# A change to a kernel

A Trainium2 kernel in Tile. Each change is traced through the code before it is run; then its result is given, and at the end why.

## The inputs

From the reference program:

~~~python
D_MODEL = 1024
BATCH = 1
SEQ = 2048
DEPTH = 1
DEC_BATCH = 1
DEC_SEQ = 512
PAST_LEN = 128
GRID_W = 64
D_MIX = D_MODEL
N_MIXERS = 4
GROUP_W = D_MIX // N_MIXERS
HEAD_DIM = 64
GROUP_HEADS = GROUP_W // HEAD_DIM
EPS = 1e-6
SGU_CHUNK = 128
DN_HEADS = GROUP_HEADS
DN_DK = HEAD_DIM
DN_DV = HEAD_DIM
DN_CHUNK = 64
CONV_K = 5
DN_CONV_CH = DN_HEADS * (2 * DN_DK + DN_DV)
ATT_HEADS = GROUP_HEADS
ATT_KV_HEADS = 2
ATT_QBLOCK = 128
ROPE_THETA = 10000.0
ROPE_AXIS_DIM = HEAD_DIM // 2
ROPE_FREQS = ROPE_AXIS_DIM // 2
POOL_WINDOWS = (2, 4, 8, 16)
POOL_GROUP = GROUP_W // len(POOL_WINDOWS)
IN_WIDTHS = (
    GROUP_W, GROUP_W, GROUP_W,
    DN_HEADS * DN_DK, DN_HEADS * DN_DK, DN_HEADS * DN_DV,
    DN_HEADS * DN_DV, 2 * DN_HEADS, 2 * DN_HEADS,
    ATT_HEADS * HEAD_DIM, ATT_KV_HEADS * HEAD_DIM,
    ATT_KV_HEADS * HEAD_DIM, ATT_HEADS * HEAD_DIM,
    GROUP_W, GROUP_W,
)
IN_COLS = sum(IN_WIDTHS)
kernel_name = "hybrid_parallel_group_encoder"
~~~

The reference program's inputs, by name, type and shape:

~~~text
x_prompt: float32 [1, 2048, 1024]
x_sample: float32 [1, 512, 1024]
norm_w: float32 [1, 1024]
w_in: float32 [1, 1024, 3088]
sgu_w: float32 [1, 4, 128, 128]
sgu_b: float32 [1, 4, 128]
conv_w: float32 [1, 5, 768]
a_log: float32 [1, 2, 4]
dt_bias: float32 [1, 2, 4]
dn_norm_w: float32 [1, 64]
q_norm_w: float32 [1, 64]
k_norm_w: float32 [1, 64]
pool_w: float32 [1, 4, 64, 64]
pool_scale: float32 [1, 256]
w_out: float32 [1, 1024, 1024]
~~~

## The kernel

This version passes the check below. Parts that the changes do not touch are left out, as marked.

~~~python
from contextlib import ExitStack
import concourse.bass as bass
import concourse.tile as tile
from concourse import mybir
from concourse._compat import with_exitstack
F32 = mybir.dt.float32
F16 = mybir.dt.float16
I32 = mybir.dt.int32
AF = mybir.ActivationFunctionType
ALU = mybir.AluOpType
AX = mybir.AxisListType
PSUM = bass.MemoryType.PSUM
DRAM = bass.MemoryType.DRAM
WS = 256.0
IWS = 1.0 / WS
MS = 1.0 / 16.0
EPS = 1e-6
KSC = 16.0
SSC = 8.0
DSC = 16.0
KNOW = False
EARLY = 4
MAGIC = float(0x5F3759DF)
class Trunk:
    BANKS = dict(A=("a0", "a1"), B=("b0", "b1"), C=("c",), D=("d0", "d1"), E=("e",),
                 S=("a0", "a1", "b1"), O=("b0",), M=("c", "d1", "d0"), X=("e",), P=("a0", "a1", "e"),
                 B0=("b0", "b1", "c", "e"), S0=("a0", "a1"), M0=("c", "b1"), X0=("e",),
                 M2=("c", "d1"), X1=("e", "d0"), X2=("e", "d0", "a0", "a1", "b1", "c"), S2=("a0", "a1", "b1"))
    def __init__(self, tc, NP, NS, ins, outs):
        self.tc, self.nc = tc, tc.nc
        self.I, self.O = ins, outs
        self.turn, self.pools = {}, []
        self.NP, self.NS = NP, NS
        self.T = NP + NS
        self.NB, self.NT = self.T // 512, self.T // 128
        self.seqs = [(0, NP), (NP, NS)]
        self.first = {s // 512 for s, n in self.seqs}
        self.last = {(s + n) // 512 - 1 for s, n in self.seqs}
    def rsqrt_pool(self, pool, y, x, shape, tag):
        G, V = self.nc.gpsimd, self.nc.vector
        t = pool.tile(shape, F32, tag=tag + "_t", name=tag + "_t", bufs=2)
        V.tensor_scalar(y.bitcast(I32), x.bitcast(I32), -0.5, MAGIC, op0=ALU.mult, op1=ALU.add)
        for _ in range(3):
            G.tensor_tensor(t, y, y, op=ALU.mult)
            G.tensor_tensor(t, t, x, op=ALU.mult)
            G.tensor_scalar(t, t, -0.5, 1.5, op0=ALU.mult, op1=ALU.add)
            G.tensor_tensor(y, t, y, op=ALU.mult)
    def rsqrt(self, pool, y, x, shape, tag):
        V = self.nc.vector
        t = pool.tile(shape, F32, tag=tag + "_t", name=tag + "_t", bufs=2)
        V.tensor_scalar(y.bitcast(I32), x.bitcast(I32), -0.5, MAGIC, op0=ALU.mult, op1=ALU.add)
        for _ in range(3):
            V.tensor_tensor(t, y, y, op=ALU.mult)
            V.scalar_tensor_tensor(t, t, -0.5, x, op0=ALU.mult, op1=ALU.mult)
            V.scalar_tensor_tensor(y, t, 1.5, y, op0=ALU.add, op1=ALU.mult)
    def pool(self, ctx, name, bufs=1, side="left"):
        p = ctx.enter_context(self.tc.tile_pool(name=name, bufs=bufs, side=side, reuse_waits="tile"))
        self.pools.append((name, p))
        return p
    def split3(self, parts, x, V=None):
        V = V or self.nc.vector
        for i, p in enumerate(parts):
            V.tensor_copy(p, x)
            if i < 2:
                V.tensor_tensor(x, x, p, op=ALU.subtract)
    def bank(self, tag, shape, name):
        g = self.BANKS[tag]
        self.turn[tag] = self.turn.get(tag, -1) + 1
        return self.ps.tile(shape, F32, tag=g[self.turn[tag] % len(g)], name=name, bufs=1)
    def split_w(self, pool, src, cols, tag, stage=None):
        nc = self.nc
        t = pool.tile([128, 2, 8, cols], F16, tag=tag, name=tag)
        for c in range(0, cols, 128):
            n = min(128, cols - c)
            w = self.stage() if stage is None else stage
            nc.sync.dma_start(w[:, :, :n], src[:, c:c + n].rearrange("(k p) c -> p k c", p=128))
            self.split_w_sb(t[:, :, :, c:c + n], w[:, :, :n])
        return t
    def stage(self):
        return self.st.tile([128, 8, 128], F32, tag="wst", name="wst")
    def split_w_sb(self, t, w):
        nc = self.nc
        nc.scalar.activation(t[:, 0], w, AF.Copy, scale=WS)
        nc.vector.scalar_tensor_tensor(t[:, 1], w, WS, t[:, 0], op0=ALU.mult, op1=ALU.subtract)
    def mm_fm(self, ps, w, x):
        pe = self.nc.tensor
        n = 0
        for k in range(8):
            for a, b in ((0, 0), (1, 0), (0, 1)):
                xk = x[k][:, b, :] if isinstance(x, list) else x[:, b, k, :]
                pe.matmul(ps, w[:, a, k, :], xk, start=n == 0, stop=n == 23)
                n += 1
    def consts(self, ctx):
        tc, nc, I = self.tc, self.nc, self.I
        self.cp = cp = self.pool(ctx, "const")
        self.nw = cp.tile([128, 8], F32, name="nw")
        self.ident = cp.tile([128, 128], F32, name="ident")
        self.ps = ctx.enter_context(tc.tile_pool(name="psum", bufs=1, space=PSUM))
        self.dram = ctx.enter_context(tc.tile_pool(name="dram", bufs=1, space=DRAM))
        NB, NT = self.NB, self.NT
        d = self.dram
        self.XS = [d.tile([128, 2, 8, 512], F16, name=f"xs{b}") for b in range(NB)]
        self.KX = [d.tile([4, 3, 64, 4, 2, 128], F16, name=f"kx{b}") for b in range(NB)]
        self.KV = [d.tile([4, 128, 512], F32, name=f"kv{b}") for b in range(NB)]
        self.MIX = [[d.tile([128, 2, 512], F16, name=f"mix{b}_{f}") for f in range(8)] for b in range(NB)]
        self.DG = [d.tile([128, 1024], F32, name=f"dg{b}") for b in range(NB)]
        self.XL = [d.tile([128, 1024], F32, name=f"xl{b}") for b in range(NB)]
        self.OD = [d.tile([128, 4, 256], F32, name=f"od{b}") for b in range(NB)]
        self.AT = [[d.tile([128, 2, 512], F16, name=f"at{t}_{i}") for i in range(2)] for t in range(NT)]
        self.SZ = [[d.tile([128, 512], F32, name=f"sz{b}_{f}") for f in range(4)] for b in range(NB)]
        self.QS = [d.tile([2, 4, 64, 512], F16, name=f"qs{b}") for b in range(NB)]
        self.KS = [d.tile([2, 2, 64, 512], F16, name=f"ks{b}") for b in range(NB)]
        self.TT = [[d.tile([128, 2, 512], F16, name=f"tt{t}_{i}") for i in range(2)] for t in range(NT)]
        self.DIF = [[d.tile([128, 512], F32, name=f"dif{b}_{f}") for f in range(2)] for b in range(NB)]
        self.MXD = [[d.tile([128, 512], F32, name=f"mxd{b}_{f}") for f in range(2)] for b in range(NB)]
        self.VT = [d.tile([128, 4, 260], F16, name=f"vt{b}") for b in range(NB)]
        self.LCJ = cp.tile([128, NT, 8], F32, name="lcj")
        self.C16 = cp.tile([128, NT, 3, 8], F16, name="c16")
        self.EG = [cp.tile([128, NT, 4], F32, name=f"eg{i}") for i in range(2)]
        self.NEG = [cp.tile([128, NT, 4], F32, name=f"neg{i}") for i in range(2)]
        self.KDS = [cp.tile([128, NT, 4], F32, name=f"kds{i}") for i in range(2)]
        self.EGT = cp.tile([128, NT, 8], F32, name="egt")
        self.RQK = cp.tile([128, NT, 8], F32, name="rqk")
    def load(self, name, shape, src=None, pool=None):
        t = (pool or self.cp).tile(shape, F32, tag=name, name=name)
        self.nc.sync.dma_start(t, self.I[name] if src is None else src)
        return t
    def late_consts(self, p):
        nc, I, cp = self.nc, self.I, self.cp
        load = lambda name, shape: self.load(name, shape, None, p)
        self.convw = load("convw", [128, 6, 5])
        self.ones2 = load("ones2", [128, 2])
        self.mg = [load("mgf", [128, 128]), load("mgb", [128, 128])]
        self.lg = [load("lgf", [128, 128]), load("lgb", [128, 128])]
        self.neg = []
        for i, n in enumerate(("negf", "negb")):
            t = cp.tile([128, 128], F16, tag=n + "h", name=n)
            nc.gpsimd.dma_start(t, I[n])
            self.neg.append(t)
        self.id16 = cp.tile([128, 128], F16, name="id16")
        nc.vector.tensor_copy(self.id16, self.ident)
        self.dnw = cp.tile([128, 1], F32, name="dnw")
        for i in range(2):
            nc.sync.dma_start(self.dnw[i * 64:i * 64 + 64, :], I["dn_norm_w"].rearrange("(p o) -> p o", o=1))
        self.mc = [load("mcf", [128, 128]), load("mcb", [128, 128])]
        self.sel = cp.tile([24, 8], F16, name="sel")
        nc.gpsimd.dma_start(self.sel, I["sel"])
    def phase1(self):
        tc, nc, I = self.tc, self.nc, self.I
        V, A, G, PE = nc.vector, nc.scalar, nc.gpsimd, nc.tensor
        NB = self.NB
        with ExitStack() as ctx:
            P = lambda n, b: self.pool(ctx, n, b, "right")
            xp, ho, sp, rp = P("x1", 5), P("h1o", 1), P("s1", 2), P("raw", 2)
            wp, he, ep, gp = P("w1", 1), P("h1e", 1), P("e1", 2), P("gt", 1)
            W, C = {}, {}
            def get_w(c, stage=None):
                if c not in W:
                    if c == "tm":
                        W[c] = self.split_w(wp, I["wtm"], 400, "wtm")
                    else:
                        W[c] = self.split_w(wp, I["wg1"][:, c * 128:(c + 1) * 128], 128, f"w1_{c}", stage)
                return W[c]
            def sgu_consts():
                C["w"] = sgu = wp.tile([128, 4, 128], F32, name="sgu")
                nc.sync.dma_start(sgu, I["sguT"])
                C["b"] = sgb = wp.tile([128, 2, 128], F32, name="sgb")
                for h in range(4):
                    nc.sync.dma_start(sgb[(h % 2) * 64:(h % 2) * 64 + 64, h // 2, :],
                                      I["sgu_b"][h:h + 1, :].to_broadcast([64, 128]))
            raws, sums = {}, {}
            def row_sums(b):
                ss = sums[b] = sp.tile([128, 4], F32, tag="ssx", name="ssx")
                for tt in range(4):
                    t0 = b * 512 + tt * 128
                    xm = sp.tile([128, 1024], F32, tag="xm", name="xm")
                    nc.sync.dma_start(xm, I["x"][t0:t0 + 128, :])
                    A.activation(xm, xm, AF.Square, accum_out=ss[:, tt:tt + 1])
            def load_x(b):
                xt = []
                def load_xt(k):
                    if b == 0 and k > 4:
                        xk = ep.tile([128, 512], F32, tag="cv", name="xt") if k < 7 else \
                            ep.tile([128, 512], F32, tag="sq", name="xt", bufs=1)
                    else:
                        xk = xp.tile([128, 512], F32, tag="xt", name="xt")
                    nc.sync.dma_start(xk, I["xT"][k * 128:(k + 1) * 128, b * 512:(b + 1) * 512])
                    xt.append(xk)
                if b == 0:
                    r0 = rp.tile([128, 6, 516], F32, tag="raw", name="sq0")
                    x0 = rp.tile([128, 6, 516], F32, tag="raw", name="sq1")
# ... lines 192 to 208 left out
                    ss = sp.tile([128, 4], F32, tag="ss0", name="ss0")
# ... lines 210 to 217 left out
                r = sp.tile([128, 4], F32, tag="rx", name="rx")
# ... lines 219 to 223 left out
                xs = (ho if b % 2 else he).tile([128, 2, 8, 512], F16, tag="xs", name="xs")
                for k in range(8):
# ... lines 226 to 228 left out
                    if k == 3:
                        C["stt"], C["act"] = stt.ins, act.ins
                    (V if b == 0 and k % 2 else G).tensor_tensor(xs[:, 1, k, :], xt[k], xs[:, 0, k, :], op=ALU.subtract)
                nc.sync.dma_start(self.XS[b], xs)
                return xs
            def conv(b):
                raw = raws[b]
                sq_ps = self.bank("C", [128, 4, 8], "ssps")
                vs, keys = [], []
                for ct in range(6):
                    cv = ep.tile([128, 512], F32, tag="cv", name="cv")
                    V.tensor_scalar(cv, raw[:, ct, 0:512], self.convw[:, ct, 0:1], None, op0=ALU.mult)
                    for i in range(1, 5):
                        V.scalar_tensor_tensor(cv, raw[:, ct, i:i + 512], self.convw[:, ct, i:i + 1], cv,
                                               op0=ALU.mult, op1=ALU.add)
                    if ct < 4:
                        s, pair = 1 - ct // 2, ct % 2
                        dst = cv if s else ep.tile([128, 512], F32, tag=f"k{pair}", name="k", bufs=1)
                        A.activation(dst, cv, AF.Silu)
                        if not s:
                            keys.append(dst)
                        hl = ep.tile([128, 2, 512], F16, tag="hl", name="hl")
                        A.activation(hl[:, 0], dst, AF.Copy, scale=KSC)
                        V.scalar_tensor_tensor(hl[:, 1], dst, KSC, hl[:, 0], op0=ALU.mult, op1=ALU.subtract)
                        for par in range(2):
                            rows = slice(par * 64, par * 64 + 64)
                            for p in range(3):
                                nc.sync.dma_start(self.KX[b][:, p, :, par * 2 + pair, s, :].rearrange("t d f -> d t f"),
                                                  hl[rows, p % 2].rearrange("d (t f) -> d t f", t=4))
                        sq = ep.tile([128, 512], F32, tag="sq", name="sq", bufs=1)
                        A.activation(sq, dst, AF.Square)
                        for tt in range(4):
                            PE.matmul(sq_ps[:, tt, s * 4 + pair:s * 4 + pair + 3:2], sq[:, tt * 128:(tt + 1) * 128],
                                      self.ones2, start=True, stop=True)
                    else:
                        v = ep.tile([128, 512], F32, tag=f"v{ct}", name="v", bufs=1)
                        C["silu"] = A.activation(v, cv, AF.Silu).ins
                        vs.append(v)
                x8 = ep.tile([128, 4, 8], F32, tag="x8", name="x8")
                V.tensor_scalar(x8, sq_ps, EPS, None, op0=ALU.add)
                r8 = self.RQK[:, b * 4:b * 4 + 4, :]
                self.rsqrt(ep, r8, x8, [128, 4, 8], "r8")
                vsc = ep.tile([128, 4, 4], F32, tag="vsc", name="vsc")
                V.tensor_tensor(vsc, x8[:, :, 0:4], r8[:, :, 0:4], op=ALU.mult)
                V.tensor_scalar(r8[:, :, 4:8], r8[:, :, 4:8], 0.125, None, op0=ALU.mult)
                for tt in range(4):
                    kv = ep.tile([128, 2, 4, 64], F32, tag="kv", name="kv")
                    tp = self.bank("B", [128, 2, 2, 2, 64], "tp")
                    for pr in range(2):
                        PE.transpose(tp[:, 0, pr].rearrange("p a d -> p (a d)"), keys[pr][:, tt * 128:(tt + 1) * 128], self.ident)
                    for pr in range(2):
                        PE.transpose(tp[:, 1, pr].rearrange("p a d -> p (a d)"),
                                     vs[pr][:, tt * 128:(tt + 1) * 128], self.ident)
                    A.activation(kv[:, 0].rearrange("p (a b) d -> p a b d", a=2),
                                 tp[:, 0].rearrange("p b a d -> p a b d"), AF.Copy)
                    V.tensor_tensor(kv[:, 1].rearrange("p (a b) d -> p a b d", a=2),
                                    tp[:, 1].rearrange("p b a d -> p a b d"),
                                    vsc[:, tt, :].rearrange("p (a b) -> p a b", a=2).unsqueeze(3).to_broadcast([128, 2, 2, 64]),
                                    op=ALU.mult)
                    nc.sync.dma_start(self.KV[b][tt], kv.rearrange("p s h d -> p (s h d)"))
            def qkv(b, xs):
                raw = rp.tile([128, 6, 516], F32, tag="raw", name="raw")
                raws[b] = raw
                for ct in range(6):
                    acc = self.bank("P", [128, 512], "acc")
                    self.mm_fm(acc, get_w(ct), xs)
                    A.activation(raw[:, ct, 2:514], acc, AF.Copy, scale=IWS)
                if b in self.first:
                    G.memset(raw[:, :, 0:2], 0.0)
                else:
                    G.tensor_copy(raw[:, :, 0:2], raws[b - 1][:, :, 512:514])
                    G.tensor_copy(raws[b - 1][:, :, 514:516], raw[:, :, 2:4])
                    conv(b - 1)
                if b in self.last:
                    G.memset(raw[:, :, 514:516], 0.0)
                    with tc.issue_after(C["exp"]) if "exp" in C else ExitStack():
                        conv(b)
            def tmajor(b, xs):
                w = get_w("tm")
                av = ep.tile([128, 4, 256], F32, tag="av", name="av", bufs=1)
                vt = ep.tile([128, 4, 2, 130], F16, tag="vt", name="vt", bufs=1)
# ... lines 310 to 327 left out
                sq = sp.tile([128, 16, 64], F32, tag="xm", name="sqa")
                A.activation(sq.rearrange("p a d -> p (a d)"), av.rearrange("p a d -> p (a d)"), AF.Square)
                s4 = ep.tile([128, 16], F32, tag="s4", name="s4")
                V.tensor_reduce(s4, sq, axis=AX.X, op=ALU.add)
                V.tensor_scalar(s4, s4, 1.0 / 64.0, EPS, op0=ALU.mult, op1=ALU.add)
                r4 = ep.tile([128, 16], F32, tag="r4", name="r4")
# ... lines 334 to 337 left out
            def sgu_mix(b, av):
                for ft in range(2):
                    mx = self.bank("D", [128, 4, 128], "mx")
                    for tt in range(4):
                        for hh in range(2):
                            h = 2 * ft + hh
                            PE.matmul(mx[hh * 64:(hh + 1) * 64, tt, :], av[:, tt, h * 64:(h + 1) * 64],
                                      C["w"][:, h, :], start=True, stop=True)
                    t1 = ep.tile([128, 4, 128], F32, tag="sq", name="t1", bufs=1)
                    V.tensor_tensor(t1, mx, C["b"][:, ft:ft + 1, :].to_broadcast([128, 4, 128]), op=ALU.add)
                    nc.sync.dma_start(self.MXD[b][ft], t1.rearrange("p t i -> p (t i)"))
            self.BA = gp.tile([128, self.NT, 16], F32, name="ba")
            self.ones = gp.tile([128, 128], F32, name="ones")
# ... lines 351 to 353 left out
            early = ho.tile([128, 2, 8, 512], F16, tag="xs", name="early").bitcast(F32).rearrange(
# ... lines 355 to 377 left out
    def gates(self, p, t0, t1):
        tc, nc, I = self.tc, self.nc, self.I
        V, A, G, PE = nc.vector, nc.scalar, nc.gpsimd, nc.tensor
# ... lines 381 to 383 left out
        T = lambda name, shape: p.tile(shape, F32, tag=name, name=name)
# ... lines 385 to 392 left out
        V.tensor_scalar(b, b, 1.0, None, op0=ALU.add)
# ... lines 394 to 396 left out
        V.tensor_tensor(xa, al, bc(dt), op=ALU.add)
        V.scalar_tensor_tensor(e, xa, -1.0, xa, op0=ALU.mult, op1=ALU.min)
        A.activation(e, e, AF.Exp)
        V.tensor_scalar(u, e, 1.0, None, op0=ALU.add)
        A.activation(l, u, AF.Ln)
        V.scalar_tensor_tensor(u, u, -1.0, e, op0=ALU.add, op1=ALU.subtract)
        V.tensor_tensor(l, l, u, op=ALU.subtract)
        V.scalar_tensor_tensor(l, xa, 0.0, l, op0=ALU.max, op1=ALU.add)
# ... lines 405 to 408 left out
        V.tensor_tensor(rk2, rk, rk, op=ALU.mult)
# ... lines 410 to 435 left out
    SRC = ("bz0", "bz1", "QA", "QB", "C", "D", "cz0", "cz1", "dz0", "dz1", "au0", "au1", "az0", "az1")
    def fold(self):
        nc, I, G, PE, A = self.nc, self.I, self.nc.gpsimd, self.nc.tensor, self.nc.scalar
        self.late = []
        self.W2, self.folded, self.nw2 = {}, {}, 0
        bd = self.wp.tile([128, 2, 128], F32, name="bd")
        G.memset(bd, 0.0)
        for g in range(4):
            r = slice((g % 2) * 64, (g % 2) * 64 + 64)
            nc.sync.dma_start(bd[r, g // 2, r], I["pool_w"][g])
        self.bd = bd
    def weights(self, *names):
        nc, I, PE, A = self.nc, self.I, self.nc.tensor, self.nc.scalar
# ... lines 449 to 455 left out
        for n in names:
            self.W2[n] = self.wp.tile([128, 2, 8, 128], F16, tag=f"w2_{self.nw2 % 6}", name="w2")
            self.nw2 += 1
            w = self.stage()
            if n in fold:
# ... lines 461 to 474 left out
    def phase2(self, names, ep, shared, after=None):
        tc, nc, I = self.tc, self.nc, self.I
        V, A, G, PE = nc.vector, nc.scalar, nc.gpsimd, nc.tensor
        NB, W = self.NB, self.W2
        second = "QA" not in names
        tags = "A" if shared else "X"
        if not second:
            wp = self.wp
            qw = wp.tile([128, 4], F32, name="qw")
# ... lines 484 to 486 left out
            pedge = wp.tile([128, 2, 2, 8], F32, name="pedge")
            nc.sync.dma_start(pedge, I["pedge"])
            pinv = wp.tile([128, 2], F32, name="pinv")
            nc.sync.dma_start(pinv, I["pinv"])
            rexp, blk = [], wp.tile([128, 8], F32, name="blk")
            nc.sync.dma_start(blk, I["blk"])
            for h in (4, 2):
                rexp.append(wp.tile([3 * h, 128], F16, name=f"rexp{h}"))
                nc.gpsimd.dma_start(rexp[-1], I[f"rexp{h}"])
            self.psc = wp.tile([128, 2], F32, name="psc")
            nc.sync.dma_start(self.psc, I["pool_scale"].rearrange("(f p) -> p f", p=128))
        def tmp(name, bufs=4):
            return ep.tile([128, 528], F32, tag="tmp", name=name, bufs=bufs)
        def tmp512(name):
            return tmp(name, 4)[:, 0:512]
        pools = {}
        def gate(n, xs, dst, tags):
            acc = self.bank(tags, [128, 512], "accz")
            self.mm_fm(acc, W[n], xs)
            A.activation(dst, acc, AF.Tanh, scale=0.5 * IWS)
            V.scalar_tensor_tensor(dst, dst, 1.0, acc, op0=ALU.add, op1=ALU.mult)
        def norm_sums(sq, h):
            sb = self.bank("A", [128, 512], "ssp")
            for tt in range(4):
                PE.matmul(sb[:, tt * h:tt * h + h], sq[:, tt * 128:tt * 128 + 128], blk[:, 0:4] if h == 4 else blk[:, 4:6],
                          start=True, stop=True)
            s = ep.tile([128, 4, h], F32, tag=f"s{h}", name="s")
            V.tensor_scalar(s.rearrange("p t h -> p (t h)"), sb[:, 0:4 * h], 1.0 / 64.0, EPS, op0=ALU.mult, op1=ALU.add)
            r = ep.tile([128, 4, h], F32, tag=f"r{h}", name="r")
            self.rsqrt_pool(ep, r, s, [128, 4, h], f"r{h}")
            r16 = ep.tile([128, 4, 3, h], F16, tag=f"r16{h}", name="r16")
            self.split3([r16[:, :, i, :] for i in range(3)], r, G)
            return r16
        def norm_turn(r16, h):
            sb = self.bank("A", [128, 512], "turned")
            for tt in range(4):
                PE.matmul(sb[0:3 * h, tt * 128:tt * 128 + 128], r16[:, tt].rearrange("p i h -> p (i h)"), self.id16,
                          start=True, stop=True)
            rt = ep.tile([12, 512], F16, tag="rt16", name="rt16", bufs=1)
            A.activation(rt[0:3 * h], sb[0:3 * h, :], AF.Copy)
            return rt
        def norm_spread(rt, h):
            rb = self.bank("A", [128, 512], "rb")
            PE.matmul(rb, rexp[0 if h == 4 else 1], rt[0:3 * h], start=True, stop=True)
            return rb
# ... lines 532 to 537 left out
                def add(o, i, r, a, c, w):
                    n = 512 + 2 * w
                    j = 8 - w
                    G.tensor_tensor(o[r, j:j + n], i[r, j - a:j - a + n], i[r, j + c:j + c + n], op=ALU.add)
# ... lines 542 to 560 left out
        def store_qk(dst, s):
            if s.shape[2] == 2:
                for half in range(2):
                    for hl in range(2):
                        nc.sync.dma_start(dst[hl, :, half * 32:half * 32 + 32, :], s[:, hl, half, :])
            else:
                for half in range(2):
                    for hl in range(2):
                        nc.sync.dma_start(dst[hl, :, half * 32:half * 32 + 32, :], s[half * 64:half * 64 + 64, hl, 0, :])
        def rope_q(b, a, c, cs):
# ... lines 571 to 577 left out
            s = ep.tile([128, 2, 2, 512], F16, tag="qk16", name="q16", bufs=1)
# ... lines 579 to 582 left out
        def finish_k(b, kt, ks, rt, cs):
            with tc.high_priority(offset=4000000):
                rb = norm_spread(rt, 2)
                V.scalar_tensor_tensor(kt, kt, qw[:, 2:3], rb, op0=ALU.mult, op1=ALU.mult)
                V.scalar_tensor_tensor(ks, ks, qw[:, 3:4], rb, op0=ALU.mult, op1=ALU.mult)
            G.tensor_tensor(kt, kt, cs[:, 0], op=ALU.mult)
            G.tensor_tensor(ks, ks, cs[:, 1], op=ALU.mult)
            G.tensor_tensor(kt, kt, ks, op=ALU.add)
            s = ep.tile([128, 2, 2, 512], F16, tag="qk16", name="k16", bufs=1)[:, :, 0:1]
            A.activation(s[:, 0, 0], kt, AF.Copy)
            G.tensor_tensor(s[:, 1, 0], kt, s[:, 0, 0], op=ALU.subtract)
            store_qk(self.KS[b], s)
        late = self.late
        for b in range(NB):
# ... lines 597 to 599 left out
            for k in range(8):
                x = self.xp.tile([128, 2, 512], F16, tag="xs2", name="xs2", bufs=8)
# ... lines 602 to 630 left out
            def col(n):
                acc = self.bank(tags, [128, 512], "accq")
                self.mm_fm(acc, W[n], xs)
                return acc
            raw = [ep.tile([128, 528], F32, tag=f"raw{f}", name="rawp") for f in range(2)]
            q = [ep.tile([128, 512], F32, tag=f"q{i}", name="q", bufs=1) for i in range(2)]
            kt, ks = [ep.tile([128, 512], F32, tag=f"k{i}", name="k", bufs=1) for i in range(2)]
# ... lines 638 to 669 left out
            cs = ep.tile([128, 2, 512], F32, tag="cs", name="cs", bufs=1)
            nc.sync.dma_start(cs, I["rope"][:, :, t0:t0 + 512])
            rope_q(b, q[0], q[1], cs)
            def k_sums(st={}, a=(b, kt, ks), sqk=sqk, cs=cs):
                with urgent():
                    st["r"] = norm_sums(sqk, 2)
                def turn():
                    with urgent():
                        st["r"] = norm_turn(st["r"], 2)
                late.extend([turn, lambda: finish_k(*a, st["r"], cs)])
# ... lines 680 to 696 left out
    def phase3(self, kp, ap, post):
        tc, nc, I = self.tc, self.nc, self.I
        V, A, G, PE, NB = nc.vector, nc.scalar, nc.gpsimd, nc.tensor, self.NB
        with ExitStack() as ctx:
            wp, ep = self.pool(ctx, "wo"), self.pool(ctx, "e3", 2, "right")
            wo = []
            for k in range(8):
                t = wp.tile([128, 2, 1024], F16, name=f"wo{k}")
# ... lines 705 to 709 left out
            def w0(b):
                return "0" if b == 0 else "2" if b == self.NB - 1 else ""
            def load_q(b, h):
                qa = ap.tile([128, 512], F16, tag="qa", name="qa")
                qb = ap.tile([65, 512], F16, tag="qb", name="qb")
                for i in range(2):
                    nc.sync.dma_start(qa[i * 64:i * 64 + 64, :], self.QS[b][0, h])
                nc.sync.dma_start(qb[0:64, :], self.QS[b][1, h])
                return qa, qb
            def row_max(seq, b, h):
# ... lines 720 to 723 left out
                mm = ap.tile([128, 4, nsc], F32, tag="mm", name="mm")
# ... lines 725 to 731 left out
                m16 = ap.tile([128, 4], F16, tag="m16", name="m16")
# ... lines 733 to 739 left out
            def attn(seq, b, h, nxt):
                s0, n, KA, KB, vt = seq
                nst, kv = n // 128, h // 2
                if h == 0:
                    ocs[b] = ap.tile([128, 4, 4, 64], F32, tag="oc", name="oc")
                oc = ocs[b]
                qa, qb = qs.pop((b, h))
                O = self.bank("O", [128, 4, 65], "O")
                for st in range(nst):
                    c = slice(st * 128, st * 128 + 128)
                    sp = self.bank("S" + w0(b), [128, 512], "sp")
                    PE.matmul(sp, KA[kv][:, c], qa, start=True, stop=False)
                    PE.matmul(sp, KB[kv][:, c], qb, start=False, stop=True)
                    e = ap.tile([128, 512], F32, tag="e", name="e", bufs=5)
                    A.activation(e, sp, AF.Exp)
                    next(nxt, None)
                    p = ap.tile([128, 2, 512], F16, tag="p", name="p", bufs=5)
                    A.activation(p[:, 0], e, AF.Copy)
                    (G if st % 4 == 1 else V).tensor_tensor(p[:, 1], e, p[:, 0], op=ALU.subtract)
                    v = vt[:, st // 4, st % 4, kv]
                    for qt in range(4):
                        q = slice(qt * 128, qt * 128 + 128)
                        for i, (w, a, z) in enumerate(((0, 0, 65), (0, 65, 129), (1, 0, 65))):
                            PE.matmul(O[:, qt, 0:z - a], p[:, w, q], v[:, a:z], start=st == 0 and qt == 0 and i == 0,
                                      stop=st == nst - 1 and i == 2, skip_group_check=True)
                rd = ap.tile([128, 4, 1], F32, tag="rd", name="rd")
                V.reciprocal(rd, O[:, :, 64:65])
# ... lines 767 to 771 left out
                for f in range(2):
                    sz = ap.tile([128, 512], F32, tag="sz3", name="sz3")
# ... lines 774 to 780 left out
            def outproj(b):
                mix = []
                for f in range(8):
                    m = ep.tile([128, 2, 512], F16, tag="mx3", name="mx3", bufs=16)
                    nc.sync.dma_start(m, self.MIX[b][f])
                    mix.append(m)
                for tt in range(4):
                    t0 = b * 512 + tt * 128
                    xr = ep.tile([128, 1024], F32, tag="xr", name="xr")
                    nc.sync.dma_start(xr, I["x"][t0:t0 + 128, :])
                    y = ep.tile([128, 1024], F32, tag="y", name="y")
                    for n in range(2):
                        op = self.bank("X" + str(max(0, b - NB + 3)), [128, 512], "op")
                        cnt = 0
                        for k in range(8):
# ... lines 796 to 803 left out
            def load_kv(s0, n):
                KA, KB = [], []
                vt = kp.tile([128, n // 512, 4, 2, 130], F16, tag=f"vt{s0}", name="vt3")
                for b in range(n // 512):
                    nc.sync.dma_start(vt[:, b].rearrange("p t k d -> p t (k d)"), self.VT[s0 // 512 + b])
                for kv in range(2):
                    ka = kp.tile([128, n], F16, tag=f"ka{s0}{kv}", name="ka")
                    kb = kp.tile([65, n], F16, tag=f"kb{s0}{kv}", name="kb")
# ... lines 812 to 865 left out
    def front(self, dp):
        nc = self.nc
        V, A, G, PE = nc.vector, nc.scalar, nc.gpsimd, nc.tensor
        TTs = [dp.tile([128, 8, 128], F32, name=f"tt{d}") for d in range(2)]
        Tns = [dp.tile([128, 8, 64], F32, name=f"tn{d}") for d in range(2)]
        for x in TTs + Tns:
            G.memset(x, 0.0)
        done, st = [], {}
        def pre(t):
            grp = "B" if done else "B0"
            kx, ky = [dp.tile([128, 4, 2, 128], F16, tag=f"kx{i}", name="kx", bufs=2) for i in range(2)]
# ... lines 877 to 879 left out
            if t % 4 == 0:
# ... lines 881 to 884 left out
                st["ct"] = dp.tile([24, 512], F16, tag="ct", name="ct", bufs=1)
                A.activation(st["ct"], ctp[0:24, :], AF.Copy)
            ct = st["ct"][:, t % 4 * 128:t % 4 * 128 + 128]
            dts, nls = [], []
            for d in range(2):
                gp = self.bank(grp, [128, 4, 128], "gp")
                PE.matmul(gp, self.id16, self.neg[d].unsqueeze(1).to_broadcast([128, 4, 128]), start=True, stop=False,
                          skip_group_check=True)
                dt = dp.tile([128, 4, 128], F32, tag="dt", name="dt", bufs=3)
                for u in range(4):
                    PE.matmul(gp[:, u, :], self.sel[:, d * 4 + u:d * 4 + u + 1].to_broadcast([24, 128]), ct,
                              start=False, stop=True, skip_group_check=True)
                for u in range(4):
                    A.activation(dt[:, u, :], gp[:, u, :], AF.Exp, bias=self.LCJ[:, t, d * 4 + u:d * 4 + u + 1])
                dts.append(dt)
            for d in range(2):
                nls.append(dp.tile([128, 4, 128], F32, tag="nl", name="nl", bufs=8 + 2 * EARLY))
            for par in range(2):
                kk = self.bank(grp, [128, 2, 2, 128], "kk")
                for pr in range(2):
                    for x in (kx, ky):
                        PE.matmul(kk[:, pr].rearrange("p s f -> p (s f)"), kx[:, par * 2 + pr, 0, :],
                                  x[:, par * 2 + pr].rearrange("p s f -> p (s f)"), start=x is kx, stop=x is ky)
                us = slice(par * 2, par * 2 + 2)
# ... lines 909 to 913 left out
            for d in range(2):
                nl = nls[d]
                dg = dp.tile([128, 4, 32], F32, tag="dg", name="dg", bufs=2)
# ... lines 917 to 924 left out
                at = dp.tile([128, 2, 512], F16, tag="at16", name="at16", bufs=1)
                A.activation(at[:, 0], dts[d].rearrange("p u f -> p (u f)"), AF.Copy)
                G.tensor_tensor(at[:, 1], dts[d].rearrange("p u f -> p (u f)"), at[:, 0], op=ALU.subtract)
                nc.sync.dma_start(self.AT[t][d], at)
                st[t, d] = nl
        def lanes(tds):
            L = len(tds) * 16
            b = tds[0][0] // 4
            done.append(b)
            nf = dp.tile([128, 1056], F32, tag="lnl", name="lnl", bufs=1)
            xf = dp.tile([128, 1056], F32, tag="lx", name="lx", bufs=1)
# ... lines 936 to 942 left out
            def dot(out, x, y, shape):
                tmp = dp.tile([128, 1024], F32, tag="ltmp", name="ltmp", bufs=1)
                n = shape[1] * shape[2] * shape[3]
                t = tmp[:, 0:n].rearrange("p (a b c) -> p a b c", a=shape[1], b=shape[2])
                V.tensor_tensor(t, x.to_broadcast(shape), y.to_broadcast(shape), op=ALU.mult)
                V.tensor_reduce(out, t, axis=AX.X, op=ALU.add)
# ... lines 949 to 957 left out
        def levels(t, d):
# ... lines 959 to 961 left out
            d32 = dp.tile([128, 8, 32], F32, tag=f"d32{d}", name="d32", bufs=1)
# ... lines 963 to 966 left out
            if d == 0:
                tnd = dp.tile([128, 8, 32], F32, tag="tnd", name="tnd", bufs=1)
# ... lines 969 to 977 left out
            P = d
            for j in range(2):
                B = 2 * P + j
# ... lines 981 to 983 left out
            z1 = dp.tile([128, 8, 64], F32, tag=f"z{d}", name="z1", bufs=1)[:, :, 0:32]
# ... lines 985 to 1009 left out
            z2 = dp.tile([128, 8, 64], F32, tag=f"z{d}", name="z2", bufs=1)
# ... lines 1011 to 1019 left out
            t16 = dp.tile([128, 2, 8, 128], F16, tag="tt16", name="tt16", bufs=1)
# ... lines 1021 to 1025 left out
    def recurrence(self, dp):
        nc = self.nc
        V, A, G, PE = nc.vector, nc.scalar, nc.gpsimd, nc.tensor
        S = {}
        done = {}
        def rec(t, d, seq):
            b, tt = t // 4, t % 4
            kx = dp.tile([128, 4, 2, 128], F16, tag="kx3", name="kx3", bufs=2)
            nc.sync.dma_start(kx.rearrange("p h s f -> p (h s f)"),
                              self.KX[b][tt, 0:2].rearrange("p d h s f -> (p d) (h s f)"))
            kv = dp.tile([128, 2, 4, 64], F32, tag="kv2", name="kv2", bufs=2)
            nc.sync.dma_start(kv.rearrange("p s h d -> p (s h d)"), self.KV[b][tt])
            at, TT = [dp.tile([128, 2, 4, 128], F16, tag=n, name=n, bufs=2) for n in ("at2", "tt2")]
            nc.sync.dma_start(at.rearrange("p i u f -> p i (u f)"), self.AT[t][d])
            nc.sync.dma_start(TT.rearrange("p i u f -> p i (u f)"), self.TT[t][d])
            kd = dp.tile([128, 4, 64], F32, tag="kd", name="kd", bufs=1)
            G.tensor_tensor(kd, kv[:, 0], self.KDS[d][:, t, :].unsqueeze(2).to_broadcast([128, 4, 64]), op=ALU.mult)
            k16 = dp.tile([128, 2, 4, 2, 64], F16, tag="kd16", name="kd16", bufs=1)
            G.tensor_tensor(k16[:, 0], kv[:, 0].unsqueeze(2).to_broadcast([128, 4, 2, 64]),
                            self.KDS[d][:, t, :].unsqueeze(2).unsqueeze(3).to_broadcast([128, 4, 2, 64]), op=ALU.mult)
            G.tensor_tensor(k16[:, 1], kd.unsqueeze(2).to_broadcast([128, 4, 2, 64]), k16[:, 0], op=ALU.subtract)
            s = S.get((seq, d))
            up = self.bank("D", [128, 512], "up")
            ks = up.rearrange("p (q h d) -> p q h d", q=2, h=4)
            o = dp.tile([128, 4, 64], F32, tag="o", name="o", bufs=2)
            PAIRS = ((0, 0), (0, 1), (1, 0))
            each = lambda x: x.unsqueeze(2).to_broadcast([128, 4, 64])
            if s is not None:
                r = dp.tile([128, 4, 64], F32, tag="r", name="r", bufs=1)
                s16 = dp.tile([128, 2, 4, 64], F16, tag=f"s16{d}", name="s16", bufs=1)
# ... lines 1056 to 1064 left out
                sn = dp.tile([128, 4, 64], F32, tag="sn", name="sn", bufs=1)
# ... lines 1066 to 1068 left out
            r16, v16 = [dp.tile([128, 2, 4, 64], F16, tag=n, name=n, bufs=1) for n in ("r16", "v16")]
# ... lines 1070 to 1080 left out
            s2 = dp.tile([128, 4, 64], F32, tag=f"S{d}", name="S", bufs=2)
# ... lines 1082 to 1094 left out
            if second:
                ol = dp.tile([128, 4, 64], F32, tag="ol", name="ol", bufs=1)
# ... lines 1097 to 1101 left out
        def post(dp, b):
            ob = dp.tile([128, 4, 4, 64], F32, tag="ob", name="ob", bufs=1)
            nc.sync.dma_start(ob.rearrange("p t h d -> p t (h d)"), self.OD[b])
            m = dp.tile([128, 4, 4], F32, tag="om", name="om", bufs=2)
            for i in range(2):
                sq = dp.tile([128, 8, 64], F32, tag="szb", name="osq", bufs=1)
# ... lines 1108 to 1113 left out
            s = dp.tile([128, 4, 4], F32, tag="os", name="os", bufs=2)
# ... lines 1115 to 1118 left out
            for f in range(2):
                sz = dp.tile([128, 512], F32, tag="szb", name="szb", bufs=1)
# ... lines 1121 to 1164 left out
    def store_mix(self, pool, b, f, y, scale, shared=False):
        nc = self.nc
        if shared:
            m = pool.tile([128, 2, 2, 512], F16, tag="qk16", name="mixs", bufs=1)[:, 0]
        else:
            m = pool.tile([128, 2, 512], F16, tag="mixs", name="mixs", bufs=2)
        nc.scalar.activation(m[:, 0], y, AF.Copy, scale=scale * MS)
        nc.vector.scalar_tensor_tensor(m[:, 1], y, scale * MS, m[:, 0], op0=ALU.mult, op1=ALU.subtract)
        nc.sync.dma_start(self.MIX[b][f], m)
def host_arrays(np, inp):
    g = {k: np.asarray(v) for k, v in inp.items()}
    xp, xs = g["x_prompt"][0], g["x_sample"][0]
    NP, NS = xp.shape[0], xs.shape[0]
# ... lines 1178 to 1198 left out
    out["ones2"] = o2
    l, i = np.arange(128)[:, None], np.arange(128)[None, :]
    f4 = np.float32
    out["mgf"], out["mgb"] = (l <= i).astype(f4), (l >= i).astype(f4)
    out["mcf"], out["mcb"] = out["mgf"] - (l <= 63).astype(f4), out["mgb"] - (l >= 64).astype(f4)
    out["lgf"], out["lgb"] = (l > i).astype(f4), (l < i).astype(f4)
    out["negf"], out["negb"] = -60000.0 * (l > i).astype(f4), -60000.0 * (l < i).astype(f4)
    out["dt_bias"], out["a_log"] = g["dt_bias"][0].reshape(8), g["a_log"][0].reshape(8)
    out["dn_norm_w"] = g["dn_norm_w"][0]
    qx = lambda part: np.concatenate([h * 64 + a * 32 + part * 16 + np.arange(16) for h in range(4) for a in range(2)])
    cat = [W["bz"], W["cq"][:, qx(0)], W["cq"][:, qx(1)], W["ck"][:, qx(0)[:64]], W["ck"][:, qx(1)[:64]], W["cz"], W["dz"], W["au"], W["az"]]
    out["wg2"] = np.concatenate(cat, 1)
# ... lines 1211 to 1227 left out
    out["rexp4"] = np.tile(blk[:, 0:4].T, (3, 1))
    out["rexp2"] = np.tile(blk[:, 4:6].T, (3, 1))
    out["sel"] = np.tile(np.eye(8, dtype=f4), (3, 1))
# ... lines 1231 to 1234 left out
    ang = np.tile(ang.reshape(32, n), (4, 1))
# ... lines 1236 to 1238 left out
def kernel(**inputs):
# ... lines 1240 to 1246 left out
    ins = {k: nc.dram_tensor("in_" + k, a.shape, _mybir.dt.from_np(a.dtype), kind="ExternalInput").ap()
           for k, a in arrays.items()}
    outs = [nc.dram_tensor(n, (s, 1024), F32, kind="ExternalOutput").ap() for n, s in (("y_prompt", NP), ("y_sample", NS))]
# ... lines 1250 to 1254 left out
~~~

## The check

Each version is built for the chip and then run in the instruction-level simulator with its race detector on. The run must end, and the outputs must be finite and agree with the reference within bounds. A version can fail by a data race, a semaphore race, a deadlock, NaN or inf, wrong values, a read of memory that it has not written, or a refusal by the build. The simulator fills memory that was never written with NaN and refuses most reads of bytes that still belong to an earlier tile. Tile gives a tile its slot at its first write; tiles of one tag take their slots in the order in which the code first writes them, while other ready work may be reordered; a deadlock over slots is found when the kernel is built.

## Change 1, to the kernel above

~~~diff
--- before.py
+++ after.py
@@ -20,6 +20,7 @@
 DSC = 16.0
 KNOW = False
 EARLY = 4
+MSK = (1, 1)
 MAGIC = float(0x5F3759DF)
 class Trunk:
     BANKS = dict(A=("a0", "a1"), B=("b0", "b1"), C=("c",), D=("d0", "d1"), E=("e",),
@@ -133,9 +134,9 @@
         self.mg = [load("mgf", [128, 128]), load("mgb", [128, 128])]
         self.lg = [load("lgf", [128, 128]), load("lgb", [128, 128])]
         self.neg = []
-        for i, n in enumerate(("negf", "negb")):
-            t = cp.tile([128, 128], F16, tag=n + "h", name=n)
-            nc.gpsimd.dma_start(t, I[n])
+        for i, n in enumerate(("capf", "capb")):
+            t = cp.tile([128, 128], F32, tag=n, name=n)
+            nc.sync.dma_start(t, I[n])
             self.neg.append(t)
         self.id16 = cp.tile([128, 128], F16, name="id16")
         nc.vector.tensor_copy(self.id16, self.ident)
@@ -454,7 +455,7 @@
         fold = {"C": (0, slice(0, 64), slice(64, 128)), "D": (0, slice(64, 128), slice(64, 128)),
                 "E": (1, slice(0, 128), slice(0, 128))}
         for n in names:
-            self.W2[n] = self.wp.tile([128, 2, 8, 128], F16, tag=f"w2_{self.nw2 % 6}", name="w2")
+            self.W2[n] = self.wp.tile([128, 2, 8, 128], F16, tag=f"w2_{self.nw2 % 5}", name="w2")
             self.nw2 += 1
             w = self.stage()
             if n in fold:
@@ -750,12 +751,12 @@
                     sp = self.bank("S" + w0(b), [128, 512], "sp")
                     PE.matmul(sp, KA[kv][:, c], qa, start=True, stop=False)
                     PE.matmul(sp, KB[kv][:, c], qb, start=False, stop=True)
-                    e = ap.tile([128, 512], F32, tag="e", name="e", bufs=5)
+                    e = ap.tile([128, 512], F32, tag="e", name="e", bufs=4)
                     A.activation(e, sp, AF.Exp)
                     next(nxt, None)
-                    p = ap.tile([128, 2, 512], F16, tag="p", name="p", bufs=5)
+                    p = ap.tile([128, 2, 512], F16, tag="p", name="p", bufs=6)
                     A.activation(p[:, 0], e, AF.Copy)
-                    (G if st % 4 == 1 else V).tensor_tensor(p[:, 1], e, p[:, 0], op=ALU.subtract)
+                    (G if st % 8 == 1 else V).tensor_tensor(p[:, 1], e, p[:, 0], op=ALU.subtract)
                     v = vt[:, st // 4, st % 4, kv]
                     for qt in range(4):
                         q = slice(qt * 128, qt * 128 + 128)
@@ -792,7 +793,7 @@
                     for n in range(2):
                         op = self.bank("X" + str(max(0, b - NB + 3)), [128, 512], "op")
                         cnt = 0
-                        for k in range(8):
+                        for k in (0, 1, 6, 7, 2, 3, 4, 5):
                             for a, c in ((0, 0), (0, 1), (1, 0)):
                                 PE.matmul(op, mix[k][:, a, tt * 128:tt * 128 + 128], wo[k][:, c, n * 512:n * 512 + 512],
                                           start=cnt == 0, stop=cnt == 23)
@@ -888,14 +889,13 @@
             dts, nls = [], []
             for d in range(2):
                 gp = self.bank(grp, [128, 4, 128], "gp")
-                PE.matmul(gp, self.id16, self.neg[d].unsqueeze(1).to_broadcast([128, 4, 128]), start=True, stop=False,
-                          skip_group_check=True)
                 dt = dp.tile([128, 4, 128], F32, tag="dt", name="dt", bufs=3)
                 for u in range(4):
                     PE.matmul(gp[:, u, :], self.sel[:, d * 4 + u:d * 4 + u + 1].to_broadcast([24, 128]), ct,
-                              start=False, stop=True, skip_group_check=True)
+                              start=True, stop=True)
                 for u in range(4):
                     A.activation(dt[:, u, :], gp[:, u, :], AF.Exp, bias=self.LCJ[:, t, d * 4 + u:d * 4 + u + 1])
+                (G, V)[MSK[d]].tensor_tensor(dt, dt, self.neg[d].unsqueeze(1).to_broadcast([128, 4, 128]), op=ALU.min)
                 dts.append(dt)
             for d in range(2):
                 nls.append(dp.tile([128, 4, 128], F32, tag="nl", name="nl", bufs=8 + 2 * EARLY))
@@ -922,7 +922,7 @@
                         A.activation(dg[r], nl[r, :, r], AF.Copy)
                 l0 = (t % 4 * 2 + d) * 16
                 nc.sync.dma_start(self.DG[t // 4][l0:l0 + 16].rearrange("(u b) (r c) -> (b r) u c", u=4, r=32), dg)
-                at = dp.tile([128, 2, 512], F16, tag="at16", name="at16", bufs=1)
+                at = dp.tile([128, 2, 512], F16, tag="at16", name="at16", bufs=2)
                 A.activation(at[:, 0], dts[d].rearrange("p u f -> p (u f)"), AF.Copy)
                 G.tensor_tensor(at[:, 1], dts[d].rearrange("p u f -> p (u f)"), at[:, 0], op=ALU.subtract)
                 nc.sync.dma_start(self.AT[t][d], at)
@@ -1047,7 +1047,7 @@
             s = S.get((seq, d))
             up = self.bank("D", [128, 512], "up")
             ks = up.rearrange("p (q h d) -> p q h d", q=2, h=4)
-            o = dp.tile([128, 4, 64], F32, tag="o", name="o", bufs=2)
+            o = dp.tile([128, 4, 64], F32, tag="o", name="o", bufs=3)
             PAIRS = ((0, 0), (0, 1), (1, 0))
             each = lambda x: x.unsqueeze(2).to_broadcast([128, 4, 64])
             if s is not None:
@@ -1202,7 +1202,7 @@
     out["mgf"], out["mgb"] = (l <= i).astype(f4), (l >= i).astype(f4)
     out["mcf"], out["mcb"] = out["mgf"] - (l <= 63).astype(f4), out["mgb"] - (l >= 64).astype(f4)
     out["lgf"], out["lgb"] = (l > i).astype(f4), (l < i).astype(f4)
-    out["negf"], out["negb"] = -60000.0 * (l > i).astype(f4), -60000.0 * (l < i).astype(f4)
+    out["capf"], out["capb"] = 3e38 * (l <= i).astype(f4), 3e38 * (l >= i).astype(f4)
     out["dt_bias"], out["a_log"] = g["dt_bias"][0].reshape(8), g["a_log"][0].reshape(8)
     out["dn_norm_w"] = g["dn_norm_w"][0]
     qx = lambda part: np.concatenate([h * 64 + a * 32 + part * 16 + np.arange(16) for h in range(4) for a in range(2)])
~~~

### Trace

1. The hunks, in order.
- a. New constant `MSK = (1, 1)`, an index into `(G, V)`.
- b. `late_consts`: `self.neg` becomes two F32 [128,128] tiles in `cp`, tags `capf`, `capb`, loaded by `nc.sync` instead of cast by `nc.gpsimd`.
- c. `weights`: tags `w2_{nw2 % 5}` instead of `% 6` in `self.wp`.
- d. `attn`: tag `e` bufs 5→4, tag `p` bufs 5→6, GpSimd share `st % 8 == 1`.
- e. `outproj`: order of `k` permuted; bank `op`, counter `cnt`.
- f. `pre`: the mask matmul into `gp` goes; four matmuls get `start=True`; a `min` on `dt` follows the Exp.
- g. `at16` bufs 1→2.
- h. `o` bufs 2→3.
- i. Host: `capf`, `capb` replace `negf`, `negb`.

2. Hunks b and i. `out["capf"]` is `3e38 * (l <= i).astype(f4)`, either float32 or converted with the other arrays; 3e38 lies below the float32 maximum of about 3.4e38, so it is finite. Source and tile are both F32, so the sync queue casts nothing. The Trainium skill, page "DMA: Bandwidth & Descriptors", ties casts to GpSimd only, so this load is legal. The names written on the host match the names read in `late_consts`. Growth is 256 to 512 bytes per partition, twice.

3. Hunk f, PSUM flags. `gp` is [128,4,128] F32, 2048 bytes, one bank. Trip u=0 writes columns 0:128 with `start=True`; u=1 writes 128:256, and so on to u=3 at 384:512. Does a later start spoil an earlier block? The Trainium skill, page "PSUM — Partial Sum Buffer", states that a first matmul clears the written bits of the bank and not the data. Each block is one matmul with `start=True, stop=True`, and nothing accumulates afterwards. The stationary operand is [24,128], so all 128 partitions are written, and the four blocks cover the 512 columns that the Exp reads. The removed matmul carried reads of `id16` and `neg` and the first write of `gp`; u=0 now takes the slot. No stale read arises.

4. Hunk f, polarity of the mask. The old matmul with `id16` put `neg[d][l, i]` at partition l, column i: `negf` is -60000 where l > i, and the Exp gave 0 there. The new `capf` is 0 where l > i and 3e38 where l <= i; `min(dt, cap)` gives 0 where masked, since the Exp is never negative, and `dt` where kept. `capb` is 0 where l < i, matching `negb`. Kept entries are the same sum without an added 0. The final `dt` equals the old one wherever the Exp result is a number or +inf.

5. Hunk f, the value on the way. `A.activation(dt[:, u, :], gp[:, u, :], AF.Exp, bias=self.LCJ[...])` now runs on masked entries unguarded. `gp[l, u, i]` is the `sel` sum of three parts of `ct` at token i, and the bias is per partition l. With the triangular `mgf`, `mgb` and centred `mcf`, `mcb` on the host, the argument has the form c_i − c_l plus a log term, with c a running sum of log decays over 128 tokens. In kept entries the difference is at most 0. In masked entries it is positive, largest at l=127, i=0 for d=0, where it is the sum of 127 decays. Can it exceed 88.7, where float32 exp overflows? That needs a mean decay of 0.70 per token. The printed `gates` lines build a softplus of `al + dt`; at an argument of 0 this is ln 2 = 0.69, and `a_log` scales it by a positive factor. A factor slightly above 1 then gives inf, while a strongly negative `dt_bias` keeps the sum small. The size of the old constant, -60000, and of the new cap, 3e38, both allow for large arguments. The lines that form `C16`, `LCJ` and the values of `dt_bias`, `a_log` are left out. So inf in `dt` between the Exp and the `min` is data-dependent, and plausible.

6. What follows such an inf. The `min` covers the whole `dt` tile in place, and `min(inf, 0)` is 0. Every later reader of `dts[d]` is traced after the `min`, and Tile orders it behind that write. No inf times 0 occurs in the printed lines. The outputs stay finite; only a check on intermediate results would see the inf. Whether the simulator refuses a non-finite activation result, the Trainium skill does not say; the printed check lists "NaN or inf" as a failure.

7. The new instruction itself. `MSK[d]` is 1 for both d, so VectorE runs it. `dt` and the broadcast `neg[d]` are both SBUF F32, both start at partition 0, so the two inputs share a quadrant. The broadcast is a step of 0 on a middle dimension with partitions in dim 0. `dt` has bufs=3 and two tiles per `pre`; the `min` adds an accessor but no tile, and waits only for four Exp and the `cap` load.

8. Hunk c. The pool has bufs=1, so each tag is one slot. Calls number nw2 = 0..4 onto `w2_0`..`w2_4`, and nw2 = 5 returns to `w2_0`; before, that return came at nw2 = 6. `phase2` reads every `W[n]` of its `names` in each trip b = 0..4 (T = 2560, NB = 5). If a group holds six names, the sixth tile waits for the release of the first, whose last read comes at b = 4, behind matmuls at b = 0 that need the sixth: a cycle found at build. `SRC` has 14 names and `fold` names C, D, E; QA, QB, C, D, E make five. The calls to `weights` and `phase2` are left out, so the group sizes cannot be counted. With groups of at most five, the next group's writes merely wait one tile sooner. This stays open.

9. Hunk d. `e` is written by the Exp, then read by the Copy and the subtract in the same trip st. Between them stands `next(nxt, None)`, whose body in `row_max` is partly left out; its printed tags are `mm` and `m16`, not `e` or `p`. Trip st=4 reuses the slot of an earlier trip, whose readers were traced earlier. For n = 2048, st runs 0..15 and GpSimd takes st = 1 and 9; its operands `e` and `p` are SBUF. Both tiles are 2048 bytes per partition, so one slot less and one more cancel.

10. Hunk e. The tuple (0,1,6,7,2,3,4,5) holds each of 0..7 once. `start=cnt == 0` and `stop=cnt == 23` follow the counter, not `k`, over 8 × 3 = 24 matmuls. Only the order of float32 summation changes.

11. Hunks g and h. `at16` gains 2048 bytes and `o` gains 1024 bytes per partition; more slots remove waits only. Hunk c frees 4096 bytes in another pool. The totals cannot be formed from the printed lines.

12. Weighing. Steps 2, 3, 4, 7, 9 and 10 close on printed lines. The tag ring of step 8 would fail first, at build, but it rests on group sizes that are not printed, and the space of step 11 is likewise unknown. The one fault that the printed lines exhibit is step 5: the guard that kept the Exp argument negative is gone, and the argument grows with 127 summed decays. The `min` line repairs the tile afterwards, so a pass is a real alternative. The forecast is that inf appears in `dt` on the way, with a pass second and a slot deadlock third.

Verdict before the run: it produces NaN or inf (chance of passing: 42 in 100).

### Result

The version produced NaN or inf.

~~~text
NonfiniteError: dt.float32@gp_4865_set:[[512, 128], [1, 128]]_acted has 2156 nonfinite elements, 13.1591796875%
~~~

## Trying a fix

Step 5 found this fault: `gp_4865` is a `gp` bank of `pre`, and the 2156 nonfinite values are 13.159% of one [128, 128] block, as the unguarded `Exp` would leave. A repair must cap the argument before `Exp`, which the later `min` cannot do.

~~~diff
--- before.py
+++ after.py
@@ -21,5 +21,4 @@
 KNOW = False
 EARLY = 4
-MSK = (1, 1)
 MAGIC = float(0x5F3759DF)
 class Trunk:
@@ -895,6 +894,7 @@
                               start=True, stop=True)
                 for u in range(4):
-                    A.activation(dt[:, u, :], gp[:, u, :], AF.Exp, bias=self.LCJ[:, t, d * 4 + u:d * 4 + u + 1])
-                (G, V)[MSK[d]].tensor_tensor(dt, dt, self.neg[d].unsqueeze(1).to_broadcast([128, 4, 128]), op=ALU.min)
+                    V.scalar_tensor_tensor(dt[:, u, :], gp[:, u, :], self.LCJ[:, t, d * 4 + u:d * 4 + u + 1], self.neg[d],
+                                           op0=ALU.add, op1=ALU.min)
+                A.activation(dt, dt, AF.Exp)
                 dts.append(dt)
             for d in range(2):
@@ -1203,5 +1203,6 @@
     out["mcf"], out["mcb"] = out["mgf"] - (l <= 63).astype(f4), out["mgb"] - (l >= 64).astype(f4)
     out["lgf"], out["lgb"] = (l > i).astype(f4), (l < i).astype(f4)
-    out["capf"], out["capb"] = 3e38 * (l <= i).astype(f4), 3e38 * (l >= i).astype(f4)
+    out["capf"] = 3e38 * (l <= i).astype(f4) - 60000.0 * (l > i).astype(f4)
+    out["capb"] = 3e38 * (l >= i).astype(f4) - 60000.0 * (l < i).astype(f4)
     out["dt_bias"], out["a_log"] = g["dt_bias"][0].reshape(8), g["a_log"][0].reshape(8)
     out["dn_norm_w"] = g["dn_norm_w"][0]
~~~

VectorE adds the bias and takes the minimum with the cap before `Exp`: masked arguments are at most -60000 and give 0, kept arguments pass unchanged. The mask matmul stays removed and no tile is added. `MSK` goes because GpSimd cannot read `gp`. The message came from a run, so the build had accepted slots and space. The shifted work between engines and a later hidden fault remain risks, both small. Chance of passing: 88 in 100.

The patched version passed the check.

The pass confirms that capping the argument before `Exp` cures the fault; it adds no order beyond the data flow. The mask matmul stays removed. Given up are the cap on the result and the engine choice by `MSK`: one `min` per tile becomes four VectorE instructions that read `gp`. The other hunks passed only together, so none is proven alone, and the patched version was not run on a chip.

## Why change 1 failed

The deciding rule comes from the message: a non-finite activation result is refused at once, before the `op=ALU.min` line can zero it. Before the change, the matmul of `self.id16` with `self.neg[d]` protected the Exp by placing -60000 in the masked entries.

On a chip likely only the checker objects: the code's `min` against 0 overwrites the masked entries before any other read (not run).

The trace in hindsight. Step 5 decided it, and its 88.7 / 127 = 0.70 holds. The form c_i − c_l was inferred, since the lines forming `C16` and `LCJ` are left out; step 8 rested on unprinted calls to `weights` and `phase2`, and the line that makes `self.wp`, to which it gives bufs=1, is not printed either. The last sentence of step 4 goes too far: in a kept entry `min` turns +inf, or a value above 3e38, into 3e38, where the old `dt` kept it.

The result settles step 6: the simulator refuses a non-finite activation result. The patched version keeps `w2_{self.nw2 % 5}`, `at16` with bufs=2 and `o` with bufs=3, and it passed, so there is no slot cycle as in step 8 and no lack of space as in step 11.

To carry over. When a change moves a mask from before an Exp (a large negative term in the argument) to after it (a `min` on the result), bound the Exp argument over the masked entries against 88.7.
